# A change to a kernel

A Trainium2 kernel in raw Bass. Each change is traced through the code before it is run; then its result is given, and at the end why.

## The inputs

From the reference program:

~~~python
D_MODEL = 1024
BATCH = 1
SEQ = 256
DEPTH = 1
DEC_BATCH = 8
DEC_SEQ = 8
PAST_LEN = 2048
PAGE_SIZE = 128
HEAD_DIM = 64
MIX_WIDTH = D_MODEL
CONV_CH = MIX_WIDTH // 4
CONV_K = 31
NSA_HEADS = MIX_WIDTH // 2 // HEAD_DIM
NSA_KV_HEADS = max(1, NSA_HEADS // 4)
GQA_GROUP = NSA_HEADS // NSA_KV_HEADS
CMP_BLOCK = 64
SEL_BLOCK = 64
N_SEL = 16
WINDOW = 512
Q_BLOCK = 64
FORCE_SCORE = 1e4
RET_HEADS = MIX_WIDTH // 4 // HEAD_DIM
RET_CHUNK = 128
N_EXPERTS = 32
TOP_K = 4
D_FF = D_MODEL
SWIGLU_LIMIT = 7.0
SWIGLU_ALPHA = 1.702
MOE_BLOCK = 128
PLE_DIM = 256
DEEPNORM_ALPHA = (2 * DEPTH) ** 0.25
DEEPNORM_BETA = (8 * DEPTH) ** -0.25
LN_EPS = 1e-5
NEG_INF = -1e30
TINY = 1e-30
COL_CONV = 2 * CONV_CH
COL_Q = NSA_HEADS * HEAD_DIM
COL_KV = 6 * NSA_KV_HEADS * HEAD_DIM
COL_GATE = 3 * NSA_HEADS
COL_RET = 4 * RET_HEADS * HEAD_DIM
IN_COLS = COL_CONV + COL_Q + COL_KV + COL_GATE + COL_RET
kernel_name = 'hybrid_conv_nsa_retention_moe_decoder_step'
~~~

The reference program's inputs, by name, type and shape:

~~~text
x_prompt: float32 [1, 256, 1024]
x_sample: float32 [8, 8, 1024]
p_prompt: float32 [1, 1, 256, 256]
p_sample: float32 [1, 8, 8, 256]
cache_nsa_kv: float32 [1, 160, 128, 4, 2, 64]
cache_win_kv: float32 [1, 8, 512, 2, 2, 64]
state_ret: float32 [1, 8, 4, 64, 64]
state_conv: float32 [1, 8, 30, 256]
page_table: int32 [8, 16]
w_in: float32 [1, 1024, 2840]
w_out: float32 [1, 1024, 1024]
conv_w: float32 [1, 31, 256]
conv_b: float32 [1, 256]
conv_ln_g: float32 [1, 256]
conv_ln_b: float32 [1, 256]
ret_norm_g: float32 [1, 256]
ln1_g: float32 [1, 1024]
ln1_b: float32 [1, 1024]
w_router: float32 [1, 1024, 32]
b_router: float32 [1, 32]
w_up: float32 [1, 32, 1024, 2048]
b_up: float32 [1, 32, 2048]
w_down: float32 [1, 32, 1024, 1024]
b_down: float32 [1, 32, 1024]
w_ple: float32 [1, 256, 1024]
w_plg: float32 [1, 1024, 1024]
ln2_g: float32 [1, 1024]
ln2_b: float32 [1, 1024]
~~~

## The kernel

This version passes the check below. Parts that the changes do not touch are left out, as marked.

~~~python
import math
F = 4
D, NPR, NB, TS = 1024, 256, 8, 8
NSM = NB * TS
NT = NPR + NSM
KT = D // 128
HD, HEADS, KV, GQ = 64, 8, 2, 4
PAST, PAGE = 2048, 128
NPG = PAST // PAGE
WIN = 512
RH, CC, CK = 4, 256, 31
NE, TOPK, FF, PLE = 32, 4, 1024, 256
CAP = 128
ROUNDS = -(-NT // CAP)
ENTRY = 16
# ... lines 16 to 19 left out
MT = [128, 128, 64]
TQ, TCK, TSK, TWK, TRQ, TRK, TA, TG, TCV, TSV, TWV, TGATE, TRV, TRG = 0, 4, 5, 6, 7, 9, 11, 13, 15, 16, 17, 18, 19, 21
NTILE = 23
def const_layout():
# ... lines 24 to 28 left out
    for group in (sizes, late):
        at = 0
# ... lines 31 to 52 left out
    put("iota", np.tile(np.arange(128.0), (128, 1)))
# ... lines 54 to 124 left out
def build(nc, A, O):
# ... lines 126 to 128 left out
    f32, f32r, i32, u32 = mybir.dt.float32, mybir.dt.float32r, mybir.dt.int32, mybir.dt.uint32
    ALU, ACT, AX = mybir.AluOpType, mybir.ActivationFunctionType, mybir.AxisListType.X
    MUL, ADD, SUB, MAXOP = ALU.mult, ALU.add, ALU.subtract, ALU.max
    JOB = jobs()
    LAY, NCONST, NLATE, LATE = const_layout()
    TE, VE, SE, GE = nc.tensor, nc.vector, nc.scalar, nc.gpsimd
    ctx = ExitStack()
    with ctx:
        def sem(name):
            return ctx.enter_context(nc.semaphore(name))
        def many(name, n):
            return [sem(f"{name}{k}") for k in range(n)]
        SLOT = 2048
        YCOLS = 2 * D + 3 * 128
        SIZE = 52960 - 8 * SLOT - YCOLS
        with nc.sbuf_tensor("early", [128, 8 * SLOT], f32) as early_part, nc.sbuf_tensor("early_rows", [128, YCOLS], f32) as early_rows:
# ... lines 145 to 149 left out
        arena = ctx.enter_context(nc.sbuf_tensor("arena", [128, SIZE], f32))
        page_ids = ctx.enter_context(nc.sbuf_tensor("page_ids", [1, NB * NPG], i32))
        items_i = ctx.enter_context(nc.sbuf_tensor("items_i", [1, 1], i32))
# ... lines 153 to 156 left out
        y_dram = nc.dram_tensor("y_dram", [NT * TOPK, D], f32).ap()
        conv_w = ctx.enter_context(nc.sbuf_tensor("conv_w", [128, 2, CK + 1], f32))
        psum = ctx.enter_context(nc.psum_tensor("psum", [128, 8, 512], f32))
# ... lines 160 to 174 left out
        C0 = U0 + NTILE * NT
# ... lines 176 to 192 left out
        def const(name, *dims):
            o, n = LAY[name]
            return split((late_sb if name in LATE else early_sb)[:, o:o + n], dims or (n,))
        ident, ones = const("ident"), const("ones")
# ... lines 197 to 208 left out
        xc.at = X0 + 3072 + 4096
# ... lines 210 to 228 left out
        S, Qbd, Vnew = su.take(2688), su.take(NB, 64), su.take(128)
# ... lines 230 to 235 left out
        acc = Cut(U0, C0).take(3, D)
        h = Cut(U0 + 3 * D, C0).take(3, D)
        ln = Cut(R0, M0).take(2, D)
        ec = Cut(X0, SIZE)
        wr, br, hu, pT, xg = ec.take(KT, NE), ec.take(NE), ec.take(2 * FF), ec.take(2, NT), ec.take(D)
        gg, uu = ec.take(8, CAP), ec.take(8, CAP)
        bup = ec.take(NE, 16)
        NI = ROUNDS * NE
        Mk, G = ec.take(3, NE), ec.take(3, 3, NE)
        lg, top8, idxf, neg_top = ec.take(NE), ec.take(3, 8), ec.take(3, TOPK), ec.take(3)
        g4, gsum = ec.take(3, TOPK), ec.take(3)
        rank, past1, past2, flat = ec.take(3, TOPK), ec.take(3, TOPK), ec.take(3, TOPK), ec.take(3, TOPK)
        r1 = ec.take(8)
# ... lines 249 to 251 left out
        ln2 = split(hu, (2, D))
        choices = gg.rearrange("p a b -> p (a b)")
        onehot, weighted = (split(choices[:, n * 3 * TOPK * NE:(n + 1) * 3 * TOPK * NE], (3, TOPK, NE)) for n in range(2))
        act_sb = Cut(U0 + 6 * D, C0).take(8, CAP)
        slots = ec.take(NI, ENTRY).bitcast(i32)
        entries = ec.take(3, TOPK, ENTRY).bitcast(i32)
        chunk_in = [arena[:, k * SLOT:(k + 1) * SLOT] for k in range(4)] + [arena[:, R0:R0 + SLOT], arena[:, M0:M0 + SLOT]]
        assert SLOT <= KT * NT and SLOT == 2 * D
        many_i = page_ids
        bdn = hu[:, 0:D]
        sg = hu[:, D:2 * D]
# ... lines 263 to 270 stand in the diff
        const_in, late_in, x_in, ids_in = sem("const_in"), sem("late_in"), sem("x_in"), sem("ids_in")
        w_in_here, cmp_here, sel_here = many("w_in_here", 4), many("cmp_here", 2), many("sel_here", NB)
# ... lines 273 to 279 stand in the diff
        pgc_ready = sem("pgc_ready")
        s_max, s_exp, s_fac, s_scaled = sem("s_max"), sem("s_exp"), sem("s_fac"), sem("s_scaled")
        pmean_ready, pc_max, pc_exp, pc_ready = sem("pmean_ready"), sem("pc_max"), sem("pc_exp"), sem("pc_ready")
        p_max, p_exp, p_fac, p_scaled = sem("p_max"), sem("p_exp"), sem("p_fac"), sem("p_scaled")
        kd_ready, qd_ready, rets_ready = sem("kd_ready"), sem("qd_ready"), sem("rets_ready")
        ret_e, ret_done, convn_in, conv_sig, mix_ready = sem("ret_e"), sem("ret_done"), sem("convn_in"), sem("conv_sig"), sem("mix_ready")
        states_ready = sem("states_ready")
        h_ready, top_ready, top_exp, sig_e = sem("h_ready"), sem("top_ready"), sem("top_exp"), sem("sig_e")
        mask_ready, G_ready, items_ready, rank_ready = sem("mask_ready"), sem("G_ready"), sem("items_ready"), sem("rank_ready")
        w_here, hi_ready, lo_ready, chunk_used = many("w_here", 6), sem("hi_ready"), sem("lo_ready"), sem("chunk_used")
        act_hi_ready, act_lo_ready = sem("act_hi_ready"), sem("act_lo_ready")
        h_stored, slots_clear, entries_in, flat_ready = sem("h_stored"), sem("slots_clear"), sem("entries_in"), sem("flat_ready")
        slots_full, xg_clear, xg_here = sem("slots_full"), sem("xg_clear"), sem("xg_here")
# ... lines 293 to 299 stand in the diff
        y_ready, y_sent, y_here, y_out = sem("y_ready"), sem("y_sent"), many("y_here", 3 * TOPK), sem("y_out")
        rows_out, states_out, wincopy_out, conv_out = sem("rows_out"), sem("states_out"), sem("wincopy_out"), sem("conv_out")
        dve_step, act_step, pool_step, dve_loop, dve_tail = sem("dve_step"), sem("act_step"), sem("pool_step"), sem("dve_loop"), sem("dve_tail")
        def bank(job):
            return JOB[job] % 8
        def ps(job):
            return psum[:, bank(job), :]
# ... lines 307 to 313 left out
        def steps(eng, s, start=0):
            n = [0]
            def seen(ins):
                n[0] += 1
                ins.then_inc(s, 1)
                eng.wait_ge(s, start + n[0])
            seen.count = n
            return seen
        PER, SPLIT = 12, 11
# ... lines 323 to 325 left out
        def page_loader(eng):
            regs = [eng.alloc_register(f"page{n}") for n in range(4)]
            def page_loads(b, dst, part, here):
                with eng.Fori(0, NPG // 4) as k:
                    eng.load(regs, page_ids[0:1, bass.ds(k * 4 + b * NPG, 4)])
                    pages = [eng.snap(reg, min_val=0, max_val=A["pages"].shape[0] - 1) for reg in regs]
                    for n, page in enumerate(pages):
                        eng.dma_start(dst[:, bass.ds(k * 1024 + n * 256, 256)],
                                      A["pages"][bass.ds(page, 1), :, part * 256:part * 256 + 256].rearrange("a p n -> (a p) n"))\
                            .then_inc(here, 16)
# ... lines 336 to 338 left out
        def window_load(eng, b):
            eng.dma_start(win[:, b % 4], A["windows"][b]).then_inc(sel_here[b], 16)
        @block.sync
        def _(sp):
            sp.dma_start(page_ids[:, :], A["page_table"]).then_inc(ids_in, 16)
# ... lines 344 to 351 left out
            sp.dma_start(early_sb, A["early"]).then_inc(const_in, 16)
            sp.dma_start(slot_dram, A["empty"]).then_inc(slots_clear, 16)
# ... lines 354 to 366 left out
            sp.dma_start(w_plg, A["w_plg"]).then_inc(plg_in, 16)
            full(sp, ("o", 2))
            sp.dma_start(late_sb, A["late"]).then_inc(late_in, 16)
            sp.dma_start(s_in, A["state_ret"]).then_inc(sin_in, 16)
            sp.dma_start(w_ple, A["w_ple"]).then_inc(ple_in, 16)
# ... lines 372 to 378 stand in the diff
            sp.wait_ge(rows_out, 16 * 13)
            sp.wait_ge(conv_out, 48)
            full(sp, ("mx", 2))
            sp.dma_start(ln, A["ln"][:, 0:2]).then_inc(ln1_in, 16)
            sp.dma_start(wr, A["w_router"]).then_inc(moe_in, 16)
            sp.dma_start(br, A["b_router"]).then_inc(moe_in, 16)
            sp.dma_start(bup, A["b_up"]).then_inc(moe_in, 16)
# ... lines 386 to 391 stand in the diff
                if c < 8:
                    dst, src = chunk_in[buf], up[e, c] if isinstance(e, int) else up[bass.ds(e, 1), c].rearrange("e p n -> (e p) n")
                else:
                    dst = chunk_in[buf].rearrange("p (a n) -> p a n", a=2)
# ... lines 396 to 408 left out
            def next_weights(i, t, e, c, buf, last=False):
                if t == (3 if last else 11):
                    sp.wait_ge(chunk_used, i * PER + (8 + t + 1 + 3))
                else:
                    sp.wait_ge(lo_ready, i * SPLIT + (8 + t + 1))
# ... lines 414 to 429 left out
            n_items = sp.value_load(items_i[0:1, 0:1], min_val=NE, max_val=NI)
            def stream(r):
                first_loads(r)
# ... lines 433 to 438 stand in the diff
                    for c in range(6):
# ... lines 440 to 450 stand in the diff
        def _(pe):
            def mm(out, lhsT, rhs, start, stop):
                return TE.matmul(out, lhsT, rhs, start=start, stop=stop, skip_group_check=True)
            def turn(out, in_):
                return TE.transpose(out, in_, ident[0:in_.shape[0], 0:in_.shape[0]])
            def close(ins, job):
                ins.then_inc(bank_full[bank(job)], 1)
# ... lines 458 to 503 left out
                close(mm(ps(job)[:, 0:32], const("headsum"), pcm, True, True), job)
# ... lines 505 to 533 left out
            for p in range(4):
# ... lines 535 to 551 left out
                pe.wait_ge(vnew_in, 32)
# ... lines 553 to 672 left out
            for z in range(2):
                job = ("ri", z)
                open_bank(pe, job)
                for hh in (z, z + 2):
                    for b in range(NB):
                        last = mm(ps(job)[0:64, hh * 64:hh * 64 + 64], q_wide[head(hh), hh // 2, b],
                                  s_in[head(hh), hh // 2, b], b == 0, b == NB - 1)
                close(last, job)
            for hp in range(2):
                job = ("rS_s", hp)
                open_bank(pe, job)
# ... lines 684 to 691 stand in the diff
                    open_bank(pe, job)
                    for k in range(2):
                        last = mm(ps(job)[0:MT[m], :], pT[:, k, tok(m)], w_ple[:, k, c * 512:c * 512 + 512], k == 0, k == 1)
# ... lines 695 to 772 left out
            for j in range(3):
                last = mm(ps(job)[:, 0:NE], ones[0:MT[j], :], Mk[0:MT[j], j], j == 0, j == 2)
# ... lines 775 to 778 left out
            open_bank(pe, job)
            pe.wait_ge(G_ready, 1)
            for m in range(3):
# ... lines 782 to 789 stand in the diff
                    open_bank(pe, job)
                    close(mm(ps(job)[0:MT[m], :], gate_parts[:, tok(m)], bias_parts[:, c * 512:c * 512 + 512], True, True), job)
            def turn_x(i):
                pe.wait_ge(xg_here, i * 16 + 16)
                for k in range(KT):
                    last = turn(psum[:, 6 + k // 4, (k % 4) * CAP:(k % 4 + 1) * CAP], xg[:, k * 128:k * 128 + 128])
                last.then_inc(x_turned, 1)
            def turn_hidden(i, many_slots, x_next, begin):
                pe.wait_ge(hu_ready, i * 4 + 4)
                pe.wait_ge(xlo_ready, x_next)
                with pe.If(many_slots > 0):
                    for s, to in ((0, 6), (1, 4)):
                        if s and not begin:
                            pe.wait_ge(y_ready, i)
                        for j in range(8):
                            last = turn(psum[:, to + j // 4, (j % 4) * CAP:(j % 4 + 1) * CAP], hu[:, 2 * j * 128 + s:2 * (j + 1) * 128:2])
                        last.then_inc(hu_turned, 1)
                with pe.If(many_slots < 1):
# ... lines 808 to 811 left out
                    last.then_inc(hu_turned, 2)
            def up_product(i, s, ready, many_slots):
                pe.wait_ge(xhi_ready, i + 1)
                pe.wait_ge(xlo_ready, i + 1)
                def product(passes):
                    for k in range(KT):
                        pe.wait_ge(hi_ready, ready + (k + 1))
                        for n_pass, (x, w) in enumerate(passes):
                            if w is w_lo:
                                pe.wait_ge(lo_ready, ready + (k + 1))
# ... lines 822 to 834 left out
            def down_product(i, first, many_slots):
                pe.wait_ge(act_hi_ready, i + 1)
                pe.wait_ge(act_lo_ready, i + 1)
# ... lines 838 to 840 left out
                def product(passes, rows):
                    for q in range(3):
                        at = (first + q) % 3
                        pe.wait_ge(hi_ready, ready + (q + 1))
                        for n_pass, (x, w) in enumerate(passes):
                            if w is w_lo:
                                pe.wait_ge(lo_ready, ready + (q + 1))
# ... lines 848 to 855 left out
                with pe.If(many_slots > 0):
                    product(((act_hi, w_hi), (act_lo, w_hi), (act_hi, w_lo)), CAP)
                with pe.If(many_slots < 1):
                    product(((act_hi, w_hi), (act_hi, w_lo)), HALF)
            def is_many(i):
                return pe.value_load(many_i[0:1, bass.ds(i, 1)], min_val=0, max_val=1)
            def item(i, begin, end):
                here = is_many(i)
                turn_hidden(i, here, i + 1 if end == NE else i + 2, begin)
                if end < NE:
                    up_product(i + 1, i * PER + 8, i * SPLIT + 8, is_many(i + 1))
                if end < NE - 1:
                    pe.wait_ge(turned_read, i * 2 + 2)
                    turn_x(i + 2)
# ... lines 870 to 878 stand in the diff
                item(i0, r == 0, 1)
                with pe.Fori(1, NE - 2) as e:
# ... lines 881 to 886 stand in the diff
            open_bank(pe, job)
            for n, k in enumerate((6, 7, 0, 1, 2, 3, 4, 5)):
                if n == 4:
# ... lines 890 to 892 left out
                for c in range(2):
                    last = mm(ps(job)[half[c], :], hT[:, k, tok(2)], w_plg[:, k, c * 512:c * 512 + 512], n == 0, n == KT - 1)
# ... lines 895 to 900 left out
            pe.wait_ge(items_ready, 1)
            n_items = pe.value_load(items_i[0:1, 0:1], min_val=NE, max_val=NI)
            stream(0)
# ... lines 904 to 909 stand in the diff
            def root(n, v):
                act.wait_ge(var_ready, n + 1)
                SE.activation(v, v, ACT.Sqrt).then_inc(std_ready, 1)
# ... lines 913 to 917 left out
            def tile_load(j):
                act.dma_start(w_in[:, j % 4], A["w_in"][j]).then_inc(w_in_here[j % 4], 16)
            act.dma_start(xT, A["xT"]).then_inc(x_in, 16)
            for j in range(4):
                tile_load(j)
            act.dma_start(convS[:, 0, :, 0:CK - 1], A["state_conv"][:, 0]).then_inc(conv_in, 16)
            act.dma_start(convS[:, 1, :, 0:CK - 1], A["state_conv"][:, 1]).then_inc(conv_in, 16)
            act.dma_start(conv_w[:, :, :], A["conv_w"]).then_inc(conv_in, 16)
            act.dma_start(vecs, A["vecs"]).then_inc(vec_in, 16)
            for j in range(NTILE):
                full(act, ("proj", j))
                scale = 0.125 if j in (TQ, TQ + 1, TQ + 2, TQ + 3, TRK, TRK + 1) else 1.0
                SE.activation(uT[:, j], ps(("proj", j))[:, 0:NT], ACT.Copy, scale=scale).then_inc(bank_free[bank(("proj", j))], 1)
# ... lines 931 to 946 left out
            act.dma_start(Vnew[0:64], kvR[0:64, 2, 5]).then_inc(vnew_in, 16)
            act.dma_start(Vnew[64:128], kvR[0:64, 2, 3]).then_inc(vnew_in, 16)
# ... lines 949 to 1031 left out
            SE.activation(bias_parts, bdn[0:3 * NE], ACT.Copy).then_inc(bias_hi, 1)
            for m in range(3):
                M = MT[m]
                act.wait_ge(top_ready, m + 1)
                SE.activation(g4[0:M, m], top8[0:M, m, 0:4], ACT.Exp, bias=neg_top[0:M, m:m + 1], accum_out=gsum[0:M, m:m + 1]).then_inc(top_exp, 1)
# ... lines 1037 to 1044 left out
            def rows_copy(i):
                act.wait_ge(x_turned, i + 1)
                SE.activation(x_hi.rearrange("p (a k) n -> p a (k n)", a=2), psum[:, 6:8, :], ACT.Copy).then_inc(xhi_ready, 1)
            def last_squash():
# ... lines 1049 to 1052 left out
                SE.activation(sg[0:64, 512:D], ps(job)[64:128], ACT.Sigmoid).then_inc(bank_free[bank(job)], 1)
# ... lines 1054 to 1057 left out
            def high(s, at, buf):
                act.wait_ge(w_here[buf], s // 6 * 16 + 16)
                act.wait_ge(chunk_used, s + 1)
                SE.activation(w_hi[:, at], chunk_in[buf], ACT.Copy).then_inc(hi_ready, 1)
            def hidden_copy(i, used):
                for n in range(4):
                    if n < 3:
                        act.wait_ge(up_done, i * 3 + (n + 1))
                    else:
                        act.wait_ge(chunk_used, used + 3)
# ... lines 1068 to 1082 stand in the diff
                    act.wait_ge(g_ready, i + 1)
                    SE.activation(act_sb, gg, ACT.Sigmoid, scale=SALPHA).then_inc(e_ready, 1)
                with act.If(many_slots < 1):
                    act.wait_ge(g_ready, i + 1)
                    SE.activation(act_sb[:, :, 0:HALF], gg[:, :, 0:HALF], ACT.Sigmoid, scale=SALPHA).then_inc(e_ready, 1)
            def hidden_high(i, many_slots):
                with act.If(many_slots > 0):
                    act.wait_ge(act_ready, i + 1)
                    SE.activation(act_hi, act_sb, ACT.Copy).then_inc(act_hi_ready, 1)
# ... lines 1092 to 1098 stand in the diff
                    act.wait_ge(w_here[(8 + t) % 6], i * 32 + ((8 + t) // 6 * 16 + 16))
                    act.wait_ge(chunk_used, s + (t + 1))
                    SE.activation(w_hi[:, (8 + t) % 3], chunk_in[(8 + t) % 6], ACT.Copy).then_inc(hi_ready, 1)
# ... lines 1102 to 1113 stand in the diff
                part(4)
                hidden_high(i, here)
                for t in range(5, 10):
                    part(t)
                hidden_copy(i + 1, s + 8)
                part(10)
                if end < NE - 1:
                    rows_copy(i + 2)
            def stream(r):
                i0 = r * NE
                for c in range(3):
# ... lines 1125 to 1128 left out
                    high(i0 * PER + c, c % 3, c % 6)
                if r:
                    rows_copy(i0)
                for c in range(3, 8):
# ... lines 1133 to 1143 stand in the diff
            for r in range(1, ROUNDS):
                with act.If(n_items > r * NE):
                    stream(r)
            for m in range(3):
                M = MT[m]
                spare, mean = gg[0:M].rearrange("p a b -> p (a b)"), y_mu[0:M, m:m + 1]
                act.wait_ge(sum_ready, m + 1)
                SE.activation(spare, acc[0:M, m], ACT.Copy, scale=-1.0 / D, accum_out=mean).then_inc(y_mean, 1)
                act.wait_ge(y_mean, m + 1)
                SE.activation(spare, acc[0:M, m], ACT.Square, bias=mean, accum_out=y_sq[0:M, m:m + 1]).then_inc(square_ready, 1)
# ... lines 1154 to 1156 left out
        def _(dve):
# ... lines 1158 to 1218 left out
            VE.tensor_tensor(gtmp, ps(("gates",))[:, 0:96].rearrange("p (a b) -> p a b", a=4),
                             const("headmask").unsqueeze(1).to_broadcast([128, 4, 24]), MUL).then_inc(bank_free[bank(("gates",))], 1)
# ... lines 1221 to 1224 left out
            def add_bias(p):
                if p:
                    full(dve, ("pt", p - 1, 5))
                for c in range(6):
# ... lines 1229 to 1231 left out
                        last = VE.tensor_tensor(S[:, 0:512], ps(job), const("tabwin"), ADD)
                    elif c == 1:
                        last = VE.tensor_tensor(S[:, 512:640], ps(job)[:, 0:128], const("tabnew", 4, 128)[:, p], ADD)
                    else:
                        at = 640 + 512 * (c - 2)
# ... lines 1237 to 1244 left out
            def compressed(p):
                job = ("sc", p)
                full(dve, job)
                VE.tensor_tensor(st, ps(job)[:, 0:32], const("tabcmp"), ADD).then_inc(bank_free[bank(job)], 1)
# ... lines 1249 to 1339 left out
            VE.tensor_tensor(pcs, pcs, mc8.unsqueeze(2).to_broadcast([128, 16, 4]), SUB).then_inc(pc_max, 1)
# ... lines 1341 to 1371 left out
            def weigh(c, decay):
                M = MT[c]
                for z in range(2):
                    job = ("att", c, z)
                    full(dve, job)
                    VE.tensor_tensor(attT[0:M, z::2, 0:M], ps(job)[0:M].rearrange("p (h e) -> p h e", h=RH)[:, z::2, 0:M],
                                     decay[0:M, z::2], MUL).then_inc(bank_free[bank(job)], 1)
# ... lines 1379 to 1390 left out
            for c in range(2):
# ... lines 1392 to 1395 left out
                if c:
                    full(dve, ("ro", 0, 1))
                    VE.tensor_tensor(q_dec, uT[:, TRQ:TRQ + 2, 128:256], const("qdec", 2, 128), MUL).then_inc(qd_ready, 1)
# ... lines 1399 to 1467 left out
            VE.memset(xg, 0.0).then_inc(xg_clear, 1)
# ... lines 1469 to 1472 left out
            for m in range(3):
# ... lines 1474 to 1498 left out
                VE.scalar_tensor_tensor(out=t, in0=t, scalar=rstd2[0:M], in1=ln[0:M, 1], op0=MUL, op1=ADD).then_inc(h_ready, 1)
# ... lines 1500 to 1514 left out
            def place(m):
# ... lines 1516 to 1520 left out
                at = rank[0:M, m]
# ... lines 1522 to 1534 left out
            def gated_embedding(m):
                M = MT[m]
                for c in range(2):
# ... lines 1538 to 1540 left out
                    VE.tensor_tensor(acc[0:M, m, cols], sg[0:M, 0:512], ple[m][0:M, cols], MUL).then_inc(sig_e, 1)
# ... lines 1542 to 1555 left out
            for n in range(ROUNDS):
                last = VE.tensor_scalar(many_f[:, n * NE:(n + 1) * NE], ps(job)[:, 0:NE], float(CAP * n + HALF), None, ALU.is_gt)
            seen(last)
            seen(VE.tensor_copy(many_i[0:1, 0:NI + 8], many_f[0:1]))
            VE.tensor_tensor(folder, ident[:, 0:HALF], ident[:, HALF:CAP], ADD).then_inc(folder_ready, 1)
            VE.tensor_reduce(r1[:, 3:4], ps(job)[:, 0:NE], AX, MAXOP).then_inc(bank_free[bank(job)], 1)
            freed(dve, job)
            seen(VE.tensor_scalar(lg[:, 0:ROUNDS], const("iota")[:, 0:ROUNDS], float(CAP), r1[:, 3:4], MUL, ALU.is_lt))
            seen(VE.tensor_reduce(r1[:, 4:5], lg[:, 0:ROUNDS], AX, ADD))
            seen(VE.tensor_scalar(r1[:, 4:5], r1[:, 4:5], float(NE), None, MUL))
            VE.tensor_copy(items_i[0:1, 0:1], r1[0:1, 4:5]).then_inc(items_ready, 1)
            dve.wait_ge(top_exp, 3)
            seen(VE.reciprocal(gsum, gsum))
            seen(VE.tensor_tensor(g4, g4, gsum.unsqueeze(2).to_broadcast([128, 3, TOPK]), MUL))
            seen(VE.tensor_tensor(by_choice(weighted), by_choice(onehot),
# ... lines 1571 to 1579 stand in the diff
            VE.tensor_copy(gate_parts, gates[0:3 * NE]).then_inc(gates_hi, 1)
# ... lines 1581 to 1587 stand in the diff
                M = MT[m]
                for c in range(2):
                    job = ("bd", m, c)
                    full(dve, job)
                    a = acc[0:M, m, c * 512:c * 512 + 512]
# ... lines 1593 to 1600 left out
            dve.wait_ge(G_ready, 1)
# ... lines 1602 to 1607 left out
            VE.memset(r1[:, 6:7], 0.0).then_inc(chunk_used, 3)
            def low(ready, at, buf):
                dve.wait_ge(hi_ready, ready + 1)
                VE.tensor_tensor(w_lo[:, at], chunk_in[buf], w_hi[:, at].bitcast(f32), SUB).then_inc(lo_ready, 1)
            def is_many(i):
                return dve.value_load(many_i[0:1, bass.ds(i, 1)], min_val=0, max_val=1)
            def rows_low(i, many_slots):
                turned = psum[:, 6:8, :].rearrange("p a (k n) -> p (a k) n", n=CAP)
                with dve.If(many_slots > 0):
                    dve.wait_ge(xhi_ready, i + 1)
                    VE.tensor_tensor(x_lo, turned, x_hi.bitcast(f32), SUB).then_inc(xlo_ready, 1)
                with dve.If(many_slots < 1):
                    dve.wait_ge(xhi_ready, i + 1)
                    VE.tensor_tensor(x_hi[:, :, HALF:], turned[:, :, 0:HALF], x_hi[:, :, 0:HALF].bitcast(f32), SUB).then_inc(xlo_ready, 1)
            LINKS = 10
            def hidden_rows(i, e, many_slots):
                bias = bup[:, bass.ds(e, 1)].rearrange("p a (s j) -> p (a s) j", s=2)
                def rows(cols, n, gate_at, up_at, gate_turned):
                    g, u = gg[:, :, cols], uu[:, :, cols]
                    dve.wait_ge(hu_turned, i * 2 + gate_turned)
                    VE.tensor_tensor(g, gate_at, bias[:, 0].unsqueeze(2).to_broadcast([128, 8, n]), ADD).then_inc(turned_read, 1)
                    dve.wait_ge(hu_turned, i * 2 + 2)
# ... lines 1630 to 1650 left out
            def hidden_low(i, many_slots):
                with dve.If(many_slots > 0):
                    dve.wait_ge(act_hi_ready, i + 1)
                    VE.tensor_tensor(act_lo, act_sb, act_hi.bitcast(f32), SUB).then_inc(act_lo_ready, 1)
                with dve.If(many_slots < 1):
                    dve.wait_ge(act_hi_ready, i + 1)
                    VE.tensor_tensor(act_hi[:, :, HALF:], act_sb[:, :, 0:HALF], act_hi[:, :, 0:HALF].bitcast(f32), SUB).then_inc(act_lo_ready, 1)
            def result_sum(i, many_slots):
                with dve.If(many_slots < 1):
                    dve.wait_ge(y_half, i + 1)
                    VE.tensor_tensor(y_rows[0:HALF].rearrange("p (c n) -> p c n", c=2), psum[0:HALF, 4:6, :],
                                     y_low.rearrange("p (c n) -> p c n", c=2), ADD).then_inc(y_ready, 1)
            def item(i, e, begin, end):
                n = PER if end < NE else 4
                here = is_many(i)
                def part(t):
                    low(i * SPLIT + (8 + t), (8 + t) % 3, (8 + t) % 6)
                for t in range(3):
                    part(t)
                if not begin:
                    result_sum(i - 1, is_many(i - 1))
                hidden_rows(i, e, here)
# ... lines 1673 to 1679 stand in the diff
                part(4)
                hidden_low(i, here)
                for t in range(5, 11):
                    part(t)
                if end < NE - 1:
                    rows_low(i + 2, is_many(i + 2))
            def stream(r):
                i0 = r * NE
                for c in range(3):
                    low(i0 * SPLIT + c, c % 3, c % 6)
                if r:
                    rows_low(i0, is_many(i0))
                else:
                    last_gated_embedding()
                for c in range(3, 8):
                    low(i0 * SPLIT + c, c % 3, c % 6)
                rows_low(i0 + 1, is_many(i0 + 1))
                item(i0, 0, True, 1)
                with dve.Fori(1, NE - 2) as e:
# ... lines 1699 to 1704 stand in the diff
            stream(0)
# ... lines 1706 to 1718 stand in the diff
            def spread_of(m):
                dve.wait_ge(square_ready, m + 1)
                v = y_sq[0:MT[m], m:m + 1]
                VE.tensor_scalar(v, v, 1.0 / D, EPS, MUL, ADD).then_inc(var2_ready, 1)
            def norm_rows(m):
                M, a = MT[m], acc[0:MT[m], m]
                dve.wait_ge(std2_ready, m + 1)
                v = y_std[0:M, m:m + 1]
# ... lines 1727 to 1737 stand in the diff
            norm_rows(2)
        @block.gpsimd
        def _(pool):
            seen = steps(pool, pool_step)
# ... lines 1742 to 1764 left out
            pool.dma_start(O["win_s"][:, 0:WIN - TS], A["cache_win"][:, TS:WIN]).then_inc(wincopy_out, 16)
# ... lines 1766 to 1775 left out
            freed(pool, ("rS", 1))
            pool.dma_start(O["ret_p"], S2).then_inc(states_out, 16)
            freed(pool, ("rS_s", 0))
# ... lines 1779 to 1785 stand in the diff
                    pool.indirect_dma_start(out=slot_dram, out_offset=bass.IndirectOffsetOnAxis(ap=flat_i[0:MT[m], m, k:k + 1], axis=0),
                                            in_=entries[0:MT[m], m, k], in_offset=None).then_inc(slots_full, 16)
            pool.wait_ge(slots_full, 16 * 3 * TOPK)
# ... lines 1789 to 1795 stand in the diff
                                        bounds_check=NT - 1, oob_is_err=False).then_inc(xg_here, 16)
            def scatter(i):
                pool.wait_ge(y_ready, i + 1)
                pool.indirect_dma_start(out=y_dram, out_offset=bass.IndirectOffsetOnAxis(ap=slots[:, i, 1:2].bitcast(u32), axis=0),
                                        in_=y_rows, in_offset=None, bounds_check=NT * TOPK - 1, oob_is_err=False).then_inc(y_sent, 16)
            def stream(r):
                i0 = r * NE
                if r:
                    pool.wait_ge(x_turned, i0)
                gather(i0)
                for e in range(1, NE):
                    pool.wait_ge(x_turned, i0 + e)
                    gather(i0 + e)
# ... lines 1809 to 1815 stand in the diff
            for r in range(1, ROUNDS):
                with pool.If(n_items > r * NE):
                    stream(r)
            for m in range(3):
                pool.wait_ge(y_out, m + 1)
                pool.dma_start(O["y"][m * 128:m * 128 + MT[m]], acc[0:MT[m], m]).then_inc(y_stored, 16)
# ... lines 1822 to 1827 left out
def lay_out(x):
# ... lines 1829 to 1834 left out
    at = {}
    o = 0
    for name, n in (("a", 256), ("g", 256), ("q", 512), ("kv", 768), ("gate", 24), ("rq", 256), ("rk", 256), ("rv", 256), ("rg", 256)):
        at[name] = w[:, o:o + n]
# ... lines 1839 to 1864 left out
    out = dict(
# ... lines 1866 to 1874 left out
        ln=spread(np.stack([a["ln1_g"][0], a["ln1_b"][0], a["ln2_g"][0], a["ln2_b"][0]])),
# ... lines 1876 to 1880 left out
def kernel(**inputs):
# ... lines 1882 to 1887 left out
    A = {k: nc.dram_tensor(f"in_{k}", v.shape, mybir.dt.from_np(v.dtype), kind="ExternalInput").ap() for k, v in arrays.items()}
# ... lines 1889 to 1900 left out
~~~

## The check

Each version is built for the chip and then run in the instruction-level simulator with its race detector on. The run must end, and the outputs must be finite and agree with the reference within bounds. A version can fail by a data race, a semaphore race, a deadlock, NaN or inf, wrong values, a read of memory that it has not written, or a refusal by the build. The simulator fills memory that was never written with NaN and refuses most reads of bytes that still belong to an earlier tile. The race detector takes semaphore waits and drains, with what follows from them, as order. Queue order serves between TensorE's matmuls and transposes, except in the row-tile case below; on another engine it does not order a compute instruction's write after an earlier compute instruction's read, whatever the distance. It also counts as data races, when nothing orders them, two engines on one PSUM bank and 32-partition quadrant, reads included; two matmuls from different row tiles of one tiling mode into one bank and quadrant; and two Pool instructions in which different Q7 cores both read or both write the same 16 partitions, the cores being counted from each operand's start partition. A wait on an engine's compute instruction covers its earlier compute instructions. Most reads of SBUF or PSUM bytes last written under another tensor's name are refused, padding included.

## Change 1, to the kernel above

~~~diff
--- before.py
+++ after.py
@@ -263,8 +263,13 @@
         assert ec.at <= SIZE
         y_rows, y_low = y_part[:, 0:D], y_part[0:HALF, D:2 * D]
         ple = [y_part[:, 0:D], y_part[:, D:2 * D], uu.rearrange("p a b -> p (a b)")]
-        y_tok = [[arena[0:MT[m], at + k * D:at + (k + 1) * D] for k in range(TOPK)] for m, at in enumerate((0, 2 * SLOT))]
-        y_tok += [[chunk_in[4 + k // 2][0:MT[2], k % 2 * D:(k % 2 + 1) * D] for k in range(TOPK)]]
+        sel = arena[:, C0 + LAY["lower"][0]:C0 + LAY["lower"][0] + 3 * 128].rearrange("p (m n) -> p m n", m=3)
+        assert LAY["headsum"][0] + 128 == LAY["lower"][0] + 3 * 128 and LAY["tabwin"][0] + 2 * D <= NCONST
+        spare_rows = [arena[:, at:at + D] for at in (C0 + LAY["tabwin"][0], C0 + LAY["tabwin"][0] + D)]
+        y_tok = [[arena[:, k * D:(k + 1) * D] for k in range(TOPK)],
+                 [h[:, 0], h[:, 1], h[:, 2], spare_rows[0]],
+                 [spare_rows[1][0:64], xg[0:64], chunk_in[2][0:64, 0:D], chunk_in[2][0:64, D:2 * D]]]
+        diag = pT.rearrange("p a b -> p (a b)")[0:64, 0:TOPK * 64].rearrange("p (k n) -> p k n", k=TOPK)
         x_hi, x_lo, act_hi, act_lo = (x_split[:, k].rearrange("p (k n) -> p k n", k=8) for k in range(4))
         bias_parts, gate_parts = x_split[0:3 * NE, 2], x_split[0:3 * NE, 3, 0:NT]
         bank_full, bank_free = many("bank_full", 8), many("bank_free", 8)
@@ -273,7 +278,7 @@
         batch_means = sem("batch_means")
         conv_in, vec_in, wout_in, plg_in, ple_in = sem("conv_in"), sem("vec_in"), sem("wout_in"), sem("plg_in"), sem("ple_in")
         sin_in, xrow_in, ln1_in, ln2_in, moe_in = sem("sin_in"), sem("xrow_in"), sem("ln1_in"), sem("ln2_in"), sem("moe_in")
-        vnew_in, pT_in = sem("vnew_in"), sem("pT_in")
+        vnew_in = sem("vnew_in")
         conv_e, conv_ready = sem("conv_e"), sem("conv_ready")
         gsig_ready, qbd_ready = sem("gsig_ready"), sem("qbd_ready")
         means_ready, cmp_max, cmp_exp, pcm_ready = sem("means_ready"), sem("cmp_max"), sem("cmp_exp"), sem("pcm_ready")
@@ -293,7 +298,8 @@
         x_turned, xhi_ready, xlo_ready = sem("x_turned"), sem("xhi_ready"), sem("xlo_ready")
         up_done, hu_ready, folder_ready, y_half = sem("up_done"), sem("hu_ready"), sem("folder_ready"), sem("y_half")
         hu_turned, turned_read, g_ready, e_ready, act_ready = sem("hu_turned"), sem("turned_read"), sem("g_ready"), sem("e_ready"), sem("act_ready")
-        bias_hi, bias_ready, gates_hi, gates_ready = sem("bias_hi"), sem("bias_ready"), sem("gates_hi"), sem("gates_ready")
+        bias_hi, gates_hi, gates_ready = sem("bias_hi"), sem("gates_hi"), sem("gates_ready")
+        sel_ready, last_full, last_read, weighed = sem("sel_ready"), sem("last_full"), sem("last_read"), sem("weighed")
         wo_shifted, plg_used = sem("wo_shifted"), sem("plg_used")
         sum_ready, square_ready, var2_ready, std2_ready, y_mean = sem("sum_ready"), sem("square_ready"), sem("var2_ready"), sem("std2_ready"), sem("y_mean")
         y_stored, var_ready, std_ready = sem("y_stored"), sem("var_ready"), sem("std_ready")
@@ -372,7 +378,7 @@
             full(sp, ("o", 3))
             sp.dma_start(w_out, A["w_out"]).then_inc(wout_in, 16)
             full(sp, ("po", 1, 3))
-            sp.dma_start(pT, A["pT"]).then_inc(pT_in, 16)
+            sp.dma_start(pT, A["pT"]).then_inc(ple_in, 16)
             freed(sp, ("rS_s", 1))
             sp.dma_start(acc[:, 0:2], A["x_rows"][0:256].rearrange("(m p) d -> p m d", p=128)).then_inc(xrow_in, 16)
             sp.dma_start(acc[0:64, 2], A["x_rows"][256:320]).then_inc(xrow_in, 16)
@@ -386,6 +392,9 @@
             for n in range(3):
                 sp.dma_start(bdn[n * NE:(n + 1) * NE, :], A["b_down"]).then_inc(moe_in, 16)
             sp.dma_start(entries, A["entries"]).then_inc(entries_in, 16)
+            sp.wait_ge(xg_clear, 1)
+            for n in range(NT * TOPK // 128):
+                sp.dma_start(y_dram[n * 128:n * 128 + 128], xg).then_inc(slots_clear, 16)
             up = A["w_up"].rearrange("e (k p) n -> e k p n", p=128)
             down = A["w_down"].rearrange("e (k a p) n -> e k p a n", p=128, a=2)
             def weights_to(e, c, buf):
@@ -433,6 +442,7 @@
                 with sp.Fori(0, NE - 2) as e:
                     item_loads(r * NE + e, e)
                 last_loads(r * NE + NE - 2)
+                sp.wait_ge(y_sent, (NE - 1) * (r + 1) * 16 + 16)
             stream(0)
             for r in range(1, ROUNDS):
                 with sp.If(n_items > r * NE):
@@ -440,11 +450,11 @@
                         i, t = (r * NE - 2, 10 + c) if c < 2 else (r * NE - 1, c - 2)
                         next_weights(i, t, 0, c, c, i == r * NE - 1)
                     stream(r)
-            sp.wait_ge(hu_turned, n_items * 2)
-            sp.dma_start(ln2, A["ln"][:, 2:4]).then_inc(ln2_in, 16)
-            sp.wait_ge(y_sent, n_items * 16 + 16)
             rows = y_dram.rearrange("(t k) d -> t k d", k=TOPK)
             for m in range(3):
+                if m == 2:
+                    sp.wait_ge(act_lo_ready, n_items)
+                    sp.dma_start(ln2, A["ln"][:, 2:4]).then_inc(ln2_in, 16)
                 for k in range(TOPK):
                     sp.dma_start(y_tok[m][k], rows[m * 128:m * 128 + MT[m], k]).then_inc(y_here[m * TOPK + k], 16)
         @block.tensor
@@ -684,8 +694,7 @@
                 for hh in (2 * hp, 2 * hp + 1):
                     last = mm(ps(job)[head(hh), :], kd[0:64, hh * 64:hh * 64 + 64], v_wide[0:64, hh], True, True)
                 close(last, job)
-            pe.wait_ge(ple_in, 16)
-            pe.wait_ge(pT_in, 16)
+            pe.wait_ge(ple_in, 32)
             for m in range(3):
                 for c in range(2):
                     job = ("ple", m, c)
@@ -782,8 +791,7 @@
                 last = turn(ps(job)[0:3 * NE, tok(m)], G[0:MT[m], m].rearrange("p a b -> p (a b)"))
             close(last, job)
             embedding_gate(1)
-            pe.wait_ge(gates_ready, 1)
-            pe.wait_ge(bias_ready, 1)
+            pe.wait_ge(gates_ready, 2)
             for m in range(3):
                 for c in range(2):
                     job = ("bd", m, c)
@@ -870,9 +878,20 @@
                 if not begin:
                     pe.wait_ge(y_ready, i)
                 down_product(i, 16 if end < NE else 8, here)
+            def last_rows(r):
+                i = r * NE + NE - 1
+                pe.wait_ge(sel_ready, 2 * r + 2)
+                pe.wait_ge(y_ready, i + 1)
+                for m, at in enumerate((0, 2, 4)):
+                    for c in range(2):
+                        last = mm(psum[0:MT[m], at + c, :], sel[:, m, 0:MT[m]], y_rows[:, c * 512:c * 512 + 512], True, True)
+                    if m < 2:
+                        last.then_inc(last_full, 1)
+                last.then_inc(last_full, 1)
             def stream(r):
                 i0 = r * NE
                 if r:
+                    pe.wait_ge(last_read, 3 * r)
                     turn_x(i0)
                 up_product(i0, i0 * PER, i0 * SPLIT, is_many(i0))
                 turn_x(i0 + 1)
@@ -881,6 +900,7 @@
                     item(i0 + e, False, 2)
                 item(i0 + NE - 2, False, NE - 1)
                 item(i0 + NE - 1, False, NE)
+                last_rows(r)
             last_on = {bank(job): job for job in JOB}
             job = ("plg", 2, 0)
             assert last_on[6] != job and last_on[7] != job
@@ -904,6 +924,12 @@
             for r in range(1, ROUNDS):
                 with pe.If(n_items > r * NE):
                     stream(r)
+            pe.wait_ge(G_ready, 2)
+            for k in range(TOPK):
+                pe.wait_ge(y_here[2 * TOPK + k], 16)
+                for c in range(2):
+                    last = mm(psum[0:64, 6 + c, :], diag[:, k], y_tok[2][k][:, c * 512:c * 512 + 512], k == 0, k == TOPK - 1)
+            last.then_inc(weighed, 1)
         @block.scalar
         def _(act):
             seen = steps(act, act_step)
@@ -1068,15 +1094,15 @@
                     SE.activation(hu[0:CAP, n * 512:n * 512 + 512], psum[0:CAP, n, :], ACT.Copy).then_inc(hu_ready, 1)
             def is_many(i):
                 return act.value_load(many_i[0:1, bass.ds(i, 1)], min_val=0, max_val=1)
-            def result_copy(i, used, many_slots):
+            def result_copy(stored, used, many_slots):
                 with act.If(many_slots > 0):
                     act.wait_ge(chunk_used, used + 3)
-                    act.wait_ge(y_sent, i * 16 + 16)
+                    act.wait_ge(y_sent, stored * 16 + 16)
                     SE.activation(y_rows[:, 0:512], psum[:, 4, :], ACT.Copy).then_inc(y_half, 1)
                     SE.activation(y_rows[:, 512:D], psum[:, 5, :], ACT.Copy).then_inc(y_ready, 1)
                 with act.If(many_slots < 1):
                     act.wait_ge(chunk_used, used + 3)
-                    act.wait_ge(y_sent, i * 16 + 16)
+                    act.wait_ge(y_sent, stored * 16 + 16)
                     SE.activation(y_low.rearrange("p (c n) -> p c n", c=2), psum[HALF:CAP, 4:6, :], ACT.Copy).then_inc(y_half, 1)
             def squash(i, many_slots):
                 with act.If(many_slots > 0):
@@ -1092,7 +1118,7 @@
                 with act.If(many_slots < 1):
                     act.wait_ge(act_ready, i + 1)
                     SE.activation(act_hi[:, :, 0:HALF], act_sb[:, :, 0:HALF], ACT.Copy).then_inc(act_hi_ready, 1)
-            def item(i, begin, end):
+            def item(i, stored, begin, end):
                 s = i * PER + 8
                 n = PER if end < NE else 4
                 def part(t):
@@ -1102,12 +1128,12 @@
                 for t in range(3):
                     part(t)
                 if not begin:
-                    result_copy(i - 1, s, is_many(i - 1))
+                    result_copy(stored - 1, s, is_many(i - 1))
                 here = is_many(i)
                 if n == 4:
                     squash(i, here)
                     hidden_high(i, here)
-                    result_copy(i, s + 4, here)
+                    result_copy(stored, s + 4, here)
                     return
                 part(3)
                 squash(i, here)
@@ -1133,11 +1159,11 @@
                     high(i0 * PER + c, c % 3, c % 6)
                 hidden_copy(i0, i0 * PER + 8)
                 rows_copy(i0 + 1)
-                item(i0, True, 1)
+                item(i0, i0 - r, True, 1)
                 with act.Fori(1, NE - 2) as e:
-                    item(i0 + e, False, 2)
-                item(i0 + NE - 2, False, NE - 1)
-                item(i0 + NE - 1, False, NE)
+                    item(i0 + e, i0 - r + e, False, 2)
+                item(i0 + NE - 2, i0 - r + NE - 2, False, NE - 1)
+                item(i0 + NE - 1, i0 - r + NE - 1, False, NE)
             stream(0)
             act.wait_ge(items_ready, 1)
             n_items = act.value_load(items_i[0:1, 0:1], min_val=NE, max_val=NI)
@@ -1571,9 +1597,12 @@
                                   g4.rearrange("p m k -> p (m k)").unsqueeze(2).to_broadcast([128, 3 * TOPK, NE]), MUL))
             seen(VE.tensor_reduce(G[:, :, 0], weighted.rearrange("p m k e -> p m e k"), AX, ADD))
             VE.tensor_copy(G[:, :, 1:3], G[:, :, 0:1].to_broadcast([128, 3, 2, NE])).then_inc(G_ready, 1)
+            for k in range(TOPK):
+                last = VE.tensor_scalar(diag[:, k], ident[0:64, 0:64], g4[0:64, 2, k:k + 1], None, MUL)
+            last.then_inc(G_ready, 1)
             dve.wait_ge(bias_hi, 1)
             third = slice(2 * NE, 3 * NE)
-            VE.tensor_tensor(bias_parts[third], bdn[third], bias_parts[third].bitcast(f32), SUB).then_inc(bias_ready, 1)
+            VE.tensor_tensor(bias_parts[third], bdn[third], bias_parts[third].bitcast(f32), SUB).then_inc(gates_ready, 1)
             gated_embedding(0)
             full(dve, ("GT",))
             gates = ps(("GT",))[:, 0:NT]
@@ -1581,7 +1610,7 @@
             dve.wait_ge(gates_hi, 1)
             second = slice(NE, 2 * NE)
             VE.tensor_tensor(gate_parts[second], gates[second], gate_parts[second].bitcast(f32), SUB).then_inc(gates_ready, 1)
-            dve.wait_ge(gates_ready, 1)
+            dve.wait_ge(gates_ready, 2)
             VE.memset(r1[:, 6:7], 0.0).then_inc(bank_free[bank(("GT",))], 1)
             gated_embedding(1)
             def add_bias_rows(m):
@@ -1673,7 +1702,6 @@
                 if n == 4:
                     hidden_product(i, here)
                     hidden_low(i, here)
-                    result_sum(i, here)
                     return
                 part(3)
                 hidden_product(i, here)
@@ -1699,6 +1727,32 @@
                     item(i0 + e, e, False, 2)
                 item(i0 + NE - 2, NE - 2, False, NE - 1)
                 item(i0 + NE - 1, NE - 1, False, NE)
+                last = i0 + NE - 1
+                VE.tensor_copy(r1[:, 5:6], slots[:, last, 0:1].bitcast(u32)).then_inc(sel_ready, 1)
+                dve.wait_ge(sel_ready, 2 * r + 1)
+                for m in range(3):
+                    ins = VE.tensor_scalar(sel[:, m], const("iota"), float(128 * m), r1[:, 5:6], ADD, ALU.is_equal)
+                ins.then_inc(sel_ready, 1)
+                with dve.If(n_items < (r + 1) * NE + 1):
+                    weigh_first()
+                result_sum(last, is_many(last))
+                for m in range(3):
+                    add_last(r, m)
+                dve.wait_ge(last_read, 3 * r + 3)
+            def weigh(m, k):
+                M = MT[m]
+                dve.wait_ge(y_here[m * TOPK + k], 16)
+                return VE.scalar_tensor_tensor(out=acc[0:M, m], in0=y_tok[m][k], scalar=g4[0:M, m, k:k + 1], in1=acc[0:M, m], op0=MUL, op1=ADD)
+            def weigh_first():
+                for k in range(TOPK):
+                    weigh(0, k).then_inc(dve_tail, 1)
+                    dve.wait_ge(dve_tail, k + 1)
+            def add_last(r, m):
+                M, at = MT[m], (0, 2, 4)[m]
+                dve.wait_ge(last_full, 3 * r + m + 1)
+                a = acc[0:M, m].rearrange("p (c n) -> p c n", c=2)
+                VE.scalar_tensor_tensor(out=a, in0=psum[0:M, at:at + 2, :], scalar=G[0:M, m, 0, NE - 1:NE], in1=a, op0=MUL, op1=ADD)\
+                    .then_inc(last_read, 1)
             rows_low(0, is_many(0))
             dve.wait_ge(items_ready, 1)
             n_items = dve.value_load(items_i[0:1, 0:1], min_val=NE, max_val=NI)
@@ -1706,13 +1760,10 @@
             for r in range(1, ROUNDS):
                 with dve.If(n_items > r * NE):
                     stream(r)
-            tail = steps(dve, dve_tail)
-            dve.wait_ge(ln2_in, 16)
+            tail = steps(dve, dve_tail, TOPK)
             def weigh_choices(m):
-                M = MT[m]
                 for k in range(TOPK):
-                    dve.wait_ge(y_here[m * TOPK + k], 16)
-                    last = VE.scalar_tensor_tensor(out=acc[0:M, m], in0=y_tok[m][k], scalar=g4[0:M, m, k:k + 1], in1=acc[0:M, m], op0=MUL, op1=ADD)
+                    last = weigh(m, k)
                     if k < TOPK - 1:
                         tail(last)
                 last.then_inc(sum_ready, 1)
@@ -1727,11 +1778,14 @@
                 tail(VE.reciprocal(v, v))
                 tail(VE.scalar_tensor_tensor(out=a, in0=a, scalar=y_mu[0:M, m:m + 1], in1=ln2[0:M, 0], op0=ADD, op1=MUL))
                 VE.scalar_tensor_tensor(out=a, in0=a, scalar=v, in1=ln2[0:M, 1], op0=MUL, op1=ADD).then_inc(y_out, 1)
-            weigh_choices(0)
+            dve.wait_ge(ln2_in, 16)
+            VE.memset(r1[:, 5:6], 0.0).then_inc(sum_ready, 1)
             weigh_choices(1)
             spread_of(0)
             norm_rows(0)
-            weigh_choices(2)
+            dve.wait_ge(weighed, 1)
+            a = acc[0:64, 2].rearrange("p (c n) -> p c n", c=2)
+            VE.tensor_tensor(a, psum[0:64, 6:8, :], a, ADD).then_inc(sum_ready, 1)
             spread_of(1)
             norm_rows(1)
             spread_of(2)
@@ -1779,7 +1833,7 @@
             freed(pool, ("rS_s", 1))
             pool.dma_start(O["ret_s"], s_in).then_inc(states_out, 16)
             pool.wait_ge(entries_in, 16)
-            pool.wait_ge(slots_clear, 16)
+            pool.wait_ge(slots_clear, 16 + NT * TOPK // 128 * 16)
             for m in range(3):
                 pool.wait_ge(flat_ready, m + 1)
                 for k in range(TOPK):
@@ -1789,7 +1843,6 @@
             pool.dma_start(slots, slot_dram.rearrange("(p n) c -> p n c", p=CAP)).then_inc(y_sent, 16)
             pool.wait_ge(y_sent, 16)
             pool.wait_ge(h_stored, 48)
-            pool.wait_ge(xg_clear, 1)
             def gather(i):
                 pool.indirect_dma_start(out=xg, out_offset=None, in_=h_dram,
                                         in_offset=bass.IndirectOffsetOnAxis(ap=slots[:, i, 0:1].bitcast(u32), axis=0),
@@ -1809,7 +1862,6 @@
                     if e >= 2:
                         scatter(i0 + e - 2)
                 scatter(i0 + NE - 2)
-                scatter(i0 + NE - 1)
             stream(0)
             pool.wait_ge(items_ready, 1)
             n_items = pool.value_load(items_i[0:1, 0:1], min_val=NE, max_val=NI)
~~~

### Trace

1. The diff in order.
   - `y_tok` moves to chunks 0 and 1, to `h` and `spare_rows`, and to `xg` and chunk 2. `sel` is put on dead constants and `diag` on `pT`.
   - `pT_in` merges into `ple_in`, and `bias_ready` into `gates_ready`. `sel_ready`, `last_full`, `last_read` and `weighed` are new.
   - SP writes ten zero blocks to `y_dram`, waits on `y_sent` at each stream's end, and moves the `ln2` load.
   - PE gains `last_rows` (banks 0-5) and a final product (banks 6, 7).
   - ACT counts `stored` apart from `i`.
   - DVE writes `diag` and `sel`, and adds the last expert directly.
   - Pool waits for `slots_clear` 176 and drops each round's last scatter.

2. Zero fill. Is `y_dram` complete where expert 31's rows are no longer scattered? NT*TOPK = 1280 = 10*128, so ten stores of `xg` cover it. SP waits `xg_clear` 1, which follows the memset. Pool waits 16 + 10*16 = 176 before the first gather writes `xg` and before any scatter, so both the reads of `xg` and the stores are ordered. Only a full total is waited for, as the Trainium skill's DMA page requires.

3. `y_sent` counts. The slots load gives 16, and each round now scatters items 0..30. At r=0 the last `result_copy(stored=31)` waits 31*16+16 = 512, exactly the slots load and 31 scatters. A middle item, 15, is copied with stored-1 = 15 and waits 256, covering scatters 0..14. At r=1, item 32 is copied by item 33, with stored = 33-1 = 32, so the wait is again 31*16+16 = 512, and no scatter lies between. SP's wait is 31*(r+1)*16+16, also reachable. No count is short.

4. Can the early loads overwrite weights still in use? `y_tok[0]` covers chunks 0 and 1. Item 31's down chunks sit at (8+t)%6 = 2, 3, 4, 5. Chunks 0 and 1 last held item 30's down weights. SP's 512 needs scatter(30), hence `y_ready` 31, hence ACT's wait `chunk_used >= used + 3` with used = 31*12+8. With the 3 preset counts this says all 380 earlier chunks are used. PE had waited on `hi_ready` and `lo_ready` for those that ACT and DVE read, so the ACT and DVE reads are also covered.

5. `y_tok[2]` uses chunk 2 and `xg`, and `ln2` uses `hu`. SP first waits `act_lo_ready` n_items. DVE's `hidden_low(31)` follows `part(0)`, whose `low` waited for ACT's `part(0)`, so chunk 2 is free. `hidden_rows` waited `hu_turned` 64, so `hu` is free as well. `xg` was last read by `turn_x(31)`, well before.

6. `h` and the spare rows. `h` was stored (`h_stored` 48, waited by Pool) before any scatter, and `act_sb` starts at U0+6*D, past it. The spare rows start at `tabwin`, whose visible reader is attention on DVE. The names behind `tabwin` are in left-out layout lines, as is the constant between `lower` and `headsum`. The asserts fix only extents, so this stays unproved.

7. `sel`. At r=0 the copy brings `sel_ready` to 1, DVE waits 1, and the last of three comparisons brings 2, where PE waits. At r=1 the values are 3 and 4. The own wait orders r1[:,5:6] before its use as a pointer scalar, which the Trainium skill's Vector page demands. sel[p,m,n] is 1 where 128m+n equals the slot's token, so `lhsT` [128 slots, MT] and `y_rows` [128, 512] give token rows. m=2 takes 64 columns, tokens 256..319.

8. Does a small item leave bad rows? `result_sum` writes `y_rows[0:64]` only. Rows 64..127 hold zeros or older result data, finite, and their `sel` rows are zero provided empty slots carry a token id out of range, as the gather's bounds check implies.

9. PSUM in `last_rows`. Banks 0-3 were copied by ACT into `hu`, and PE waited `hu_ready` 128. Banks 4, 5 were read by ACT and, for small items, DVE; `y_ready` 32 covers both, since DVE waited `y_half`. Each bank gets one start=True product. DVE reads banks 0,1, then 2,3, then 4,5 at `last_full` 1, 2, 3. The next round's PE waits `last_read` 3 before `turn_x` and reuse.

10. Is there a cycle with `weigh_first` before `result_sum(31)`? It waits `y_here[0..3]`, which needs SP, which needs scatter(30) and `y_ready` 31. ACT or DVE gave that before this point in item 31. SP issues m=0 before its `act_lo_ready` wait. No cycle. The If holds in exactly one executed round: n_items <= 32(r+1), while the stream needs n_items > 32r. `n_items` is bound before `stream(0)` runs.

11. acc[0] order. The DVE wait on `sel_ready` covers earlier writes, `dve_tail` runs 1..4 with a wait after each, and `add_last` follows. `last_read` 3 is waited before the tail. `steps(..., TOPK)` starts at 4, which matches. `sum_ready` becomes 1 by the memset, 2 after m=1 and 3 after m=2, as ACT expects.

12. Values. Expert 31's contribution is G[m,0,31] times its row. Its `y_dram` row is zero, so it is counted once.

13. Final product. `diag` is written after PE's rank product was full to DVE, later in PE order than the `pT` reads. `diag[:,k]` is 64x64 with g4 on the diagonal, symmetric. Rows are K=64 at partition 0, with groups k=0..3 in banks 6 and 7. Those banks' last readers precede `act_lo_ready` 32, which `down_product` waited. `G_ready` 2, `y_here` 8..11 and `weighed` 1 close the rest. DVE's add has one PSUM input.

14. Merged semaphores. `ple_in` 32 is a full total of two DMAs. `gates_ready` takes both increments from DVE, and both waits ask 2. `G_ready` 1 and 2 are from DVE in order.

15. Weighing. The riskiest access is the load into chunks 0 and 1 while item 31 still runs, closed by `act.wait_ge(chunk_used, used + 3)` before `y_ready` 31. The unseen constant layout is the remaining doubt. The forecast is a pass.

Verdict before the run: it passes the check (chance of passing: 80 in 100).

### Result

The version passed the check. It also gave the right result on a Trainium2 chip.

## Why change 1 passed

A near version failed with a data race:

~~~text
RaceCondition: Single-core race (core 0)
READ(arena) without proper synchronization with prior op WRITE(arena) which is DVE instruction #1227, but this READ is only synchronized with DVE instructions through #1226.
[cut]
~~~

From that version to this one (the hunks that bear on the fault; 6 others are left out):

~~~diff
--- before.py
+++ after.py
@@ -1740,4 +1739,5 @@
                 for m in range(3):
                     add_last(r, m)
+                dve.wait_ge(last_read, 3 * r + 3)
             def weigh(m, k):
                 M = MT[m]
@@ -1762,5 +1762,4 @@
                     stream(r)
             tail = steps(dve, dve_tail, TOPK)
-            dve.wait_ge(last_read, 1)
             def weigh_choices(m):
                 for k in range(TOPK):
~~~

DVE adds the last expert into `acc` in `add_last(r, 0)`, `(r, 1)` and `(r, 2)`, each with `.then_inc(last_read, 1)`. The tail then has `weigh_choices(1)` read `acc[0:M, 1]` on the same engine. DVE issue order does not make that read safe: the Trainium skill's Vector page says that the DRAIN does not make a same-engine read-after-write safe, and the check takes waits as order. `y_here` and `ln2_in` come from DMAs that need no `add_last`, so neither covers it. The line that does is `dve.wait_ge(last_read, 3 * r + 3)`: 3 after round 0, all three adds.

The near version had only `dve.wait_ge(last_read, 1)` before the tail. That covers `add_last(0, 0)` alone when one round runs. The message fits: synchronized through #1226, likely `add_last(0, 0)`, but not with the write #1227, likely `add_last(0, 1)`. The reader is likely `weigh(1, 0)`; the message does not name it.

The other hunks between the two versions are not printed, so nothing is said of them here. In this version a second round would end with 62 scatters and the slots load, 63*16 = 1008, and SP's wait there asks 31*2*16+16 = 1008.

The trace in hindsight. The forecast was right. Step 11 decided it: "`last_read` 3 is waited before the tail". It speaks only of the acc[0] order and does not name the read of `acc[0:M, 1]` in `weigh_choices(1)`, the likely place of the near version's race. Step 15 ranked the load into chunks 0 and 1 as riskiest instead. Steps 6 and 8 rested on left-out lines, the constant layout and the token id of empty slots; the pass settles both for the check's inputs. Round 1 counts in step 3 hold by the code, but the result does not say whether a second round ran.

To carry over. When partial results are added by several DVE instructions that count up one semaphore, check that the wait before the later DVE reads reaches the count of the last such write, not the first. When a scatter per round is dropped, recount every wait on that semaphore for a second round.
